# A change to a kernel

A Trainium2 kernel in Tile for eight cores. Each change is traced through the code before it is run; then its result is given, and at the end why.

## The inputs

From the reference program:

~~~python
D_MODEL = 1024
BATCH = 1
SEQ = 256
DEPTH = 2
GRID_W = 64
CTX_LEN = 256
NA_HEADS = 8
NA_HEAD_DIM = 64
NA_KH = 8
NA_KW = 16
NA_W = NA_HEADS * NA_HEAD_DIM
MLA_HEADS = 8
MLA_NOPE = 64
MLA_ROPE = 32
MLA_V = 64
MLA_Q_LORA = 256
MLA_KV_LORA = 128
MLA_OUT_W = MLA_HEADS * MLA_V
ROPE_THETA = 10000.0
Q_BLOCK = 128
MIX_W = NA_W + MLA_OUT_W
IN_COLS = 3 * NA_W + MLA_Q_LORA + MLA_KV_LORA + MLA_ROPE
SPLITS = [NA_W, 2 * NA_W, 3 * NA_W, 3 * NA_W + MLA_Q_LORA, 3 * NA_W + MLA_Q_LORA + MLA_KV_LORA]
POOL_WINDOWS = (2, 4, 8, 16)
POOL_GROUPS = len(POOL_WINDOWS)
POOL_GROUP = D_MODEL // POOL_GROUPS
FFN_DIM = 2816
N_EXPERTS = 8
TOP_K = 2
EXPERT_DIM = 3584
N_ATTN_LAYERS = (DEPTH + 1) // 2
N_POOL_LAYERS = DEPTH // 2
DEEPNORM_ALPHA = (2 * DEPTH) ** 0.25
DEEPNORM_BETA = (8 * DEPTH) ** -0.25
LN_EPS = 1e-5
RMS_EPS = 1e-6
kernel_name = 'hybrid_na_mla_pool_moe_trunk'
~~~

The reference program's inputs, by name, type and shape, before any split over the cores:

~~~text
x: bfloat16 [1, 256, 1024]
c: bfloat16 [1, 1024]
ctx: bfloat16 [1, 256, 1024]
c_ctx: bfloat16 [1024]
mod_w: bfloat16 [2, 1024, 6144]
mod_b: bfloat16 [2, 6144]
ln1_g: bfloat16 [2, 1024]
ln1_b: bfloat16 [2, 1024]
ln2_g: bfloat16 [2, 1024]
ln2_b: bfloat16 [2, 1024]
attn_w_in: bfloat16 [1, 1024, 1952]
na_rel_bias: bfloat16 [1, 8, 15, 31]
mla_q_norm: bfloat16 [1, 256]
mla_w_q_up: bfloat16 [1, 256, 768]
mla_kv_norm: bfloat16 [1, 128]
mla_w_kv_up: bfloat16 [1, 128, 1024]
attn_w_out: bfloat16 [1, 1024, 1024]
ffn_w_gate: bfloat16 [1, 1024, 2816]
ffn_w_up: bfloat16 [1, 1024, 2816]
ffn_w_down: bfloat16 [1, 2816, 1024]
pool_w: bfloat16 [1, 4, 256, 256]
pool_scale: bfloat16 [1, 1024]
moe_router: bfloat16 [1, 1024, 8]
moe_w_gate: bfloat16 [1, 8, 1024, 3584]
moe_w_up: bfloat16 [1, 8, 1024, 3584]
moe_w_down: bfloat16 [1, 8, 3584, 1024]
~~~

## The kernel

This version passes the check below. Parts that the changes do not touch are left out, as marked.

~~~python
import numpy as np
import ml_dtypes
import concourse.bass as bass
from concourse import mybir
F32 = mybir.dt.float32
BF = mybir.dt.bfloat16
I32 = mybir.dt.int32
U32 = mybir.dt.uint32
ACT = mybir.ActivationFunctionType
ALU = mybir.AluOpType
AX = mybir.AxisListType
ALL = ("core_a", "core_b", "hbm")
GROUPS = [list(range(8))]
ALPHA = 4 ** 0.25
# ... lines 15 to 30 left out
def _tables():
# ... lines 32 to 57 left out
    for q in range(256):
        qc = q % 64
        st = min(max(qc - 8, 0), 48)
        for k in range(256):
            if not (st <= k % 64 < st + 16):
                mask[q, k] = BIG
    mask = mask.reshape(2, 128, 256).transpose(1, 0, 2)
    cnt = np.zeros((8, 4, 32), np.float32)
    for g, w in enumerate((2, 4, 8, 16)):
        h = w // 2
        lo = np.clip(t - h, 0, 256)
        hi = np.clip(t + h, 0, 256)
        cnt[:, g, :] = (1.0 / (hi - lo)).reshape(8, 32)
    return tq, tk, fold, mask, cnt
def _norm_t(nc, i, ptiles, sums, pst, sb, ident, pT):
    p = ptiles[i]
    ri = sb([128, 1])
    nc.vector.reciprocal(ri[:], sums[i][:])
    nc.vector.tensor_scalar(out=p[:], in0=p[:], scalar1=ri[:], scalar2=None, op0=ALU.mult)
    ptp = pst([128, 4, 128], BF)
    for kt in range(4):
        nc.tensor.transpose(ptp[:, kt, :], p[:, 128 * kt:128 * kt + 128], ident[:])
    dst = pT[:, i // 2, :, 128 * (i % 2):128 * (i % 2) + 128]
    if i % 2:
        nc.scalar.copy(dst, ptp[:])
    else:
        nc.vector.tensor_copy(dst, ptp[:])
def kernel(tc, ins, outs):
# ... lines 86 to 89 left out
    ident_d = nc.inline_tensor(np.eye(128).astype(bf), name="ident")
    flip_d = nc.inline_tensor(np.ascontiguousarray(np.eye(128)[::-1]).astype(bf), name="flip")
    tq_d = nc.inline_tensor(tq_np, name="tq")
    tk_d = nc.inline_tensor(tk_np, name="tk")
    fold_d = nc.inline_tensor(fold_np, name="fold")
    mask_d = nc.inline_tensor(np.ascontiguousarray(mask_np).astype(bf), name="namask")
# ... lines 96 to 102 stand in the diff
        tc.sbuf_pool(name="const", bufs=1) as cp,
        tc.sbuf_pool(name="bw", bufs=1) as bp,
        tc.sbuf_pool(name="work", bufs=1) as kp,
        tc.sbuf_pool(name="moe", bufs=3) as ep,
        tc.tile_pool(name="ps", bufs=8, space=bass.MemoryType.PSUM) as ps,
        tc.manual_schedule(engines={mybir.EngineType.SP, mybir.EngineType.Activation, mybir.EngineType.DVE, mybir.EngineType.PE}),
    ):
        pid = nc.partition_id()
        uid = [0]
        early = tc.sbuf_pool(name="early", bufs=1)
        wp = early.__enter__()
        cur = [wp]
        def sb(shape, dt=F32, pool=None, name=None):
            uid[0] += 1
            return (pool or cur[0]).tile(shape, dt, name=name or f"t{uid[0]}")
# ... lines 118 to 129 stand in the diff
        nc.scalar.dma_start(out=cT[:, 0:1], in_=ins["c"].rearrange("a p -> p a"))
        nc.scalar.dma_start(out=cT[:, 1:2], in_=ins["c_ctx"][:].rearrange("(p a) -> p a", a=1))
        m0 = wp.tile([128, 2048], BF, name="m0")
# ... lines 133 to 137 left out
        ident = cp.tile([128, 128], BF, name="ident_s")
        ld(out=ident[:], in_=ident_d[:])
# ... lines 140 to 145 left out
        tkt = cp.tile([64, 64], F32, name="tkt")
        ld(out=tkt[:], in_=tk_d[bass.ds(pid, 1), :, :].rearrange("a p f -> p (a f)"))
        fold = cp.tile([64, 128], F32, name="fold_s")
# ... lines 149 to 157 left out
        def then(out_, in_):
            us = 2 * int(np.prod(out_.shape)) / 330e3
            steps.append((us, out_, in_))
        def release(us, after=None):
            if after is not None:
                jk = sb([1, 1], after.dtype, pool=kp)
                ld(out=jk[:], in_=after)
            while steps and us > 0:
                c, o_, i_ = steps.pop(0)
                ld(out=o_, in_=i_)
                us -= c
# ... lines 169 to 186 left out
        for t in range(2):
            for a_ in range(2):
                src = bass.AP(rb_, (6 - 2 * t + a_) * 31 - 48, [[1, 64], [31, 4], [1, 64]])
                then(nab[64 * a_:64 * a_ + 64, t, :].rearrange("p (a b) -> p a b", a=4), src)
        flip = cp.tile([128, 128], BF, name="flip_s")
# ... lines 192 to 206 left out
        cnt = cp.tile([128, 128], F32, name="cnt_s")
# ... lines 208 to 214 left out
        rw = bp.tile([128, 8, 8], BF, name="rw", offset=23552)
        then(rw[:], ins["moe_router"][0].rearrange("(k p) e -> p k e", p=128))
        tri = cp.tile([128, 128], BF, name="tri_s")
# ... lines 218 to 224 stand in the diff
        io512 = cp.tile([128, 512], F32, name="io512_s")
        then(io512[:], io512_d[:].to_broadcast([128, 512]))
        lnr = cp.tile([128, 2, 128], BF, name="lnr")
        for i, nm in enumerate(("ln2_g", "ln2_b")):
            then(lnr[:, i, :], ins[nm][1:2, bass.ds(pid * 128, 128)].to_broadcast([128, 128]))
        grow, brow = lnr[:, 0, :], lnr[:, 1, :]
        def load_expert(e):
            if e == 5:
                wgu = bp.tile([128, 2, 8, 448], BF, name="wgu5", offset=0)
                wd = bp.tile([128, 4, 1024], BF, name="wd5", offset=14336)
            else:
                pool_e = lp if e in (3, 4) else ep
# ... lines 237 to 243 stand in the diff
                    then(wgu[:, i, 4 * hf:4 * hf + 4, :], src[:, 4 * hf:4 * hf + 4, :])
            dsrc = ins["moe_w_down"][0, e]
            for t in range(3):
                then(wd[:, t, :], dsrc[128 * t:128 * t + 128, :])
            then(wd[64:128, 3, :], dsrc[384:448, :])
        for e in range(3):
            load_expert(e)
        ones = cp.tile([128, 128], BF, name="ones")
        nc.vector.memset(ones[:], 1.0)
        onesm = cp.tile([128, 3, 128], BF, name="onesm")
        for i, n in enumerate((1024, 256, 128)):
            nc.vector.memset(onesm[:, i, :], 1.0 / n)
        zer = cp.tile([128, 512], BF, name="zer")
        nc.gpsimd.memset(zer[:], 0.0)
        onesf = cp.tile([128, 8], F32, name="onesf")
        nc.vector.memset(onesf[:], 1.0)
        eps6 = cp.tile([128, 1], F32, name="eps6")
        nc.vector.memset(eps6[:], 1e-6)
        th = sb([128, 2])
        nc.scalar.activation(th[:], cT[:], ACT.Exp, scale=-1.0)
        nc.vector.tensor_scalar(out=th[:], in0=th[:], scalar1=1.0, scalar2=None, op0=ALU.add)
        nc.vector.reciprocal(th[:], th[:])
        sf = sb([128, 2])
        nc.vector.tensor_tensor(sf[:], th[:], cT[:], ALU.mult)
        s4 = sb([128, 4], BF)
        nc.vector.tensor_copy(s4[:, 0:2], sf[:])
        nc.vector.tensor_tensor(s4[:, 2:4], sf[:], s4[:, 0:2], ALU.subtract)
        pm = pst([128, 16, 4])
# ... lines 272 to 274 left out
        nc.scalar.copy(pmS[:], pm[:, :, 2:4])
        e1 = sb([128, 32])
        nc.vector.tensor_tensor(e1[:].rearrange("p (s b) -> p b s", s=2), pm[:, :, 0:2], pmS[:], ALU.add)
        e1r = sb([128, 8, 32])
        gather(e1[:], "R p f -> S p R f", e1r[:])
        release(6.5, after=e1[0:1, 0:1])
# ... lines 281 to 283 left out
        xo = kp.tile([128, 8, 64], BF, name="xo")
# ... lines 285 to 287 left out
        mb = sb([128, 96], pool=kp)
# ... lines 289 to 292 left out
        def lnp(i, l):
            return par[:, 16 * i + 8 * l:16 * i + 8 * l + 8]
# ... lines 295 to 304 left out
        def bc(v, n=32):
            return v.unsqueeze(2).to_broadcast([128, 8, n])
# ... lines 307 to 309 left out
        for s in range(2):
            sl = slice(32 * s, 32 * s + 32)
# ... lines 312 to 314 left out
        for s in range(2):
            sl = slice(32 * s, 32 * s + 32)
# ... lines 317 to 333 left out
        for m in range(2):
            nc.scalar.activation(sq[:, 32 * m:32 * m + 32], pq[m], ACT.Square)
        nc.scalar.activation(sq[:, 64:128], pkv, ACT.Square)
        pss = pst([128, 96])
# ... lines 338 to 342 left out
        nc.scalar.activation(rs[:], rs[:], ACT.Exp, scale=-0.5)
        trk = sb([64, 64])
        nc.vector.tensor_tensor(trk[:], pkr, tkt[:], ALU.mult)
        lat = sb([128, 192])
        pfold = pst([128, 64])
        mm(pfold[:], lhsT=fold[:], rhs=trk[:], start=True, stop=True)
        nc.scalar.copy(lat[:, 128:192], pfold[:])
        for m in range(2):
            nc.vector.scalar_tensor_tensor(lat[:, 32 * m:32 * m + 32], pq[m], gqk[:, m:m + 1], rs[:, 0:32], ALU.mult, ALU.mult)
        nc.vector.scalar_tensor_tensor(lat[:, 64:128], pkv, gqk[:, 2:3], rs[:, 32:96], ALU.mult, ALU.mult)
        e2 = sb([128, 384], BF)
        nc.vector.tensor_copy(e2[:, 0:192], lat[:])
        nc.vector.tensor_tensor(e2[:, 192:384], lat[:], e2[:, 0:192], ALU.subtract)
        xT = wp.tile([128, 8, 512], BF, name="xT")
        for t in range(4):
            px = pst([128, 8, 128], BF)
            for k in range(8):
                nc.tensor.transpose(px[:, k, :], xtok[:, t, 128 * k:128 * k + 128], ident[:])
            if t == 1:
                nc.scalar.copy(xT[:, :, 128 * t:128 * t + 128], px[:])
            else:
                nc.vector.tensor_copy(xT[:, :, 128 * t:128 * t + 128], px[:])
# ... lines 365 to 371 stand in the diff
                if k == 6:
                    nc.gpsimd.tensor_scalar(out=hT[:, k, sl], in0=xT[:, k, sl], scalar1=md[:, s, 8 + k:9 + k],
                                            scalar2=md[:, s, k:k + 1], op0=ALU.mult, op1=ALU.add)
                elif k % 4 == 3:
                    nc.scalar.activation(hT[:, k, sl], xT[:, k, sl], ACT.Identity,
                                         scale=md[:, s, 8 + k:9 + k], bias=md[:, s, k:k + 1])
                else:
                    nc.vector.tensor_scalar(out=hT[:, k, sl], in0=xT[:, k, sl], scalar1=md[:, s, 8 + k:9 + k],
                                            scalar2=md[:, s, k:k + 1], op0=ALU.mult, op1=ALU.add)
# ... lines 381 to 384 left out
        pqa = pst([64, 256])
        for k in range(8):
            mm(pqa[:], lhsT=wna[:, k, 0, :], rhs=hT[:, k, 256:512], start=(k == 0), stop=(k == 7))
        pka = pst([64, 512])
# ... lines 389 to 394 left out
        pqm = pst([128, 256])
# ... lines 396 to 401 left out
        pkn = pst([64, 512])
# ... lines 403 to 425 left out
        for t in range(2):
            sl = slice(128 * t, 128 * t + 128)
# ... lines 428 to 454 left out
        def s_trans(i, eng):
            ptp = pst([128, 4, 128], BF)
            for kt in range(4):
                nc.tensor.transpose(ptp[:, kt, :], pb[i][:, 128 * kt:128 * kt + 128], ident[:])
            dst = pT[:, i // 2, :, 128 * (i % 2):128 * (i % 2) + 128]
            if eng == "act":
                nc.scalar.copy(dst, ptp[:])
            else:
                nc.vector.tensor_copy(dst, ptp[:])
        def s_pv(h):
            v = (va, vb)[h]
            sl = slice(64 * h, 64 * h + 64)
            for kt in range(4):
                mm(po[sl, :], lhsT=v[:, kt, :], rhs=pT[:, h, kt, :], start=(kt == 0), stop=(kt == 3))
# ... lines 469 to 472 left out
        nc.scalar.copy(va[:], pva[:])
# ... lines 474 to 479 left out
        nc.scalar.copy(vb[:], pvb[:])
# ... lines 481 to 488 left out
        prS = sb([128, 80])
        nc.scalar.copy(prS[:], pr[:, :, 2])
        e1b = sb([128, 80])
# ... lines 492 to 497 stand in the diff
        s_pv(1)
        nc.vector.tensor_copy(oT[64:128, :], po[64:128, :])
        mv = sb([128, 80], pool=kp)
        def modv(l, ch):
            o = ch * 8 - 16 if l == 0 else 32 + ch * 8
# ... lines 503 to 518 stand in the diff
                for h in range(2):
                    inc += cc.remote_dma_broadcast_einops(yr_[h][:], ya[h][:].rearrange("p d f t -> p d (f t)"), remote_sem=r,
                                                          rearrange="R P S F -> S P R F")
# ... lines 522 to 546 stand in the diff
            st = sb([128, 32], name="ln_st")
# ... lines 548 to 584 stand in the diff
        gps = sb([128, 8], pool=kp)
# ... lines 586 to 597 stand in the diff
        for c in range(3):
            rows = 128 if c < 2 else 96
            pgu = pst([128, 2, 256])
            for i, w in enumerate((fg, fu)):
                for k in range(8):
                    mm(pgu[0:rows, i, :].rearrange("p (r t) -> p r t", r=8), lhsT=w[:, k, 128 * c:128 * c + rows], rhs=hv[:, k, :, :],
                       start=(k == 0), stop=(k == 7))
            t = sb([128, 256], BF, name="glu_t")
            nc.scalar.activation(t[0:rows, :], pgu[0:rows, 0, :], ACT.Silu)
            nc.vector.tensor_tensor(hid[0:rows, c, :], t[0:rows, :], pgu[0:rows, 1, :], ALU.mult)
        nc.scalar.preload_act_table_set("natural_log_exp_and_others")
        yps = ytiles()
        for f in range(8):
# ... lines 611 to 627 stand in the diff
        nc.scalar.copy(hx[:, :, 40:48], hal4[:, bass.ds(pid + 2, 1), :, 0:8].rearrange("p a f t -> p (a f) t"))
        sw = [sb([128, 8, 48]) for _ in range(4)]
        nc.vector.tensor_tensor(sw[0][:, :, 0:47], hx[:, :, 0:47], hx[:, :, 1:48], ALU.add)
        nc.vector.tensor_tensor(sw[1][:, 2:8, 0:45], sw[0][:, 2:8, 0:45], sw[0][:, 2:8, 2:47], ALU.add)
        nc.vector.tensor_tensor(sw[2][:, 4:8, 0:41], sw[1][:, 4:8, 0:41], sw[1][:, 4:8, 4:45], ALU.add)
        nc.vector.tensor_tensor(sw[3][:, 6:8, 0:33], sw[2][:, 6:8, 0:33], sw[2][:, 6:8, 8:41], ALU.add)
        av = sb([128, 8, 32])
        for g, st in enumerate((7, 6, 4, 0)):
            ci = cnt[:, 32 * g:32 * g + 32].unsqueeze(1).to_broadcast([128, 2, 32])
            nc.vector.tensor_tensor(av[:, 2 * g:2 * g + 2, :], sw[g][:, 2 * g:2 * g + 2, st:st + 32], ci, ALU.mult)
        mix = sb([128, 8, 32], BF)
        nc.vector.tensor_tensor(mix[:], av[:], hx[:, :, 8:40], ALU.subtract)
        py = pst([128, 8, 32])
        for g in range(4):
            for o in range(2):
# ... lines 643 to 649 stand in the diff
        nc.vector.tensor_tensor(h2l[:], h2[:], h2h[:], ALU.subtract)
        mid.__exit__(None, None, None)
# ... lines 652 to 657 stand in the diff
                mm(plT[:, 32 * i:32 * i + 32], lhsT=rw[:, k, :], rhs=hh[:, k, :], start=(k == 0 and i == 0), stop=(k == 7),
                   skip_group_check=True)
        lT = sb([8, 2, 16, 2])
        nc.vector.tensor_copy(lT[:].rearrange("e i p j -> e (i p j)"), plT[:])
        h2s = sb([16, 2, 1024], BF)
        pht = [pst([16, 1024], BF) for _ in range(2)]
        plg = pst([16, 2, 8])
# ... lines 665 to 719 stand in the diff
        mm(prk[:, 0:8], lhsT=tri[:], rhs=msk[:, 0:8], start=True, stop=True)
        mm(prk[:, 8:16], lhsT=tri[:], rhs=msk[:, 8:16], start=True, stop=False)
        mm(prk[:, 8:16], lhsT=ones[:], rhs=msk[:, 0:8], start=False, stop=True)
        cnti = sb([1, 8], I32)
        nc.vector.tensor_scalar(out=cnti[:], in0=prk[0:1, 16:24], scalar1=48.0, scalar2=None, op0=ALU.max)
        rks = sb([128, 16])
        nc.vector.tensor_tensor(rks[:], prk[:, 0:16], msk[:], ALU.mult)
        ysl = mp.tile([128, 8, 768], BF, name="ysl", bufs=1)
        hse = [mp.tile([128, 8, 256], BF, name=f"hse{b}", bufs=1) for b in range(2)]
        hid2 = [mp.tile([128, 4, 256], BF, name=f"hid2{b}", bufs=1) for b in range(2)]
# ... lines 730 to 739 stand in the diff
        off = sb([128, 9])
        nc.vector.memset(off[:, 0:1], 0.0)
        nc.vector.tensor_tensor_scan(off[:, 1:9], onesf[:, 0:8], nb[:], 0.0, ALU.mult, ALU.add)
        offi = sb([1, 8], I32)
        nc.vector.tensor_copy(offi[:], off[0:1, 0:8])
        pos = sb([128, 2, 8])
        nc.vector.tensor_tensor(pos[:], prk[:, 0:16].rearrange("p (j e) -> p j e", j=2),
                                off[:, 0:8].unsqueeze(1).to_broadcast([128, 2, 8]), ALU.add)
        nc.gpsimd.tensor_tensor(pos[:], pos[:], msk[:].rearrange("p (j e) -> p j e", j=2), ALU.mult)
        yps.append(pst([128, 2, 256]))
        ET = mybir.EngineType
# ... lines 751 to 763 stand in the diff
            for b in bs:
                for f in range(2):
                    for j in range(2):
                        mm(pgu[b][:, f, :].shape_from_register(spe), lhsT=h2t[:, j, 256 * b + 128 * f:256 * b + 128 * f + 128],
                           rhs=st[:, j, :].shape_from_register(spe), start=(j == 0), stop=(j == 1))
                nc.scalar.activation(hse[e % 2][:, 2 * b:2 * b + 2, :].shape_from_register(sac), pgu[b][:].shape_from_register(sac), ACT.Copy)
        def gate_up(e, spe):
            for c in range(4):
                lo, c0 = (0, 128 * c) if c < 3 else (64, 320)
                for i in range(2):
                    for k in range(8):
# ... lines 775 to 782 stand in the diff
                    mm(yps[f // 2][:, f % 2, :].shape_from_register(spe), lhsT=wts[e][1][:, c, 128 * f:128 * f + 128],
                       rhs=hid2[e % 2][:, c, :].shape_from_register(spe), start=(c == 0 and f % 2 == 0), stop=(c == 3), skip_group_check=True)
        def y_out(e):
            if e == 0:
                o_d = o_a = 0
            else:
                o_d = rload(offi[0:1, e:e + 1], ET.DVE, 0, 512)
                o_a = rload(offi[0:1, e:e + 1], ET.Activation, 0, 512)
# ... lines 791 to 796 stand in the diff
            for q in range(2):
                for r in range(8):
# ... lines 799 to 804 stand in the diff
        for e in range(8):
            if e + 1 < 8:
                select(e + 1)
            gate_up(e, sp[e][0])
            if e == 7:
                nc.scalar.preload_act_table_set("natural_log_exp_and_others")
            if e + 1 < 8:
                sp[e + 1] = counts(e + 1)
                gather_e(e + 1, *sp[e + 1], range(3))
            down(e, sp[e][0], 0)
# ... lines 815 to 843 stand in the diff
            for j in range(2):
                nc.tensor.transpose(pG[:, q, 128 * j:128 * j + 128], gsl[:, j, 128 * q:128 * q + 128], ident[:])
# ... lines 846 to 870 stand in the diff
        nc.vector.tensor_reduce(tot[:], ssr[:].rearrange("p r f -> p f r"), AX.X, ALU.add)
        nc.vector.tensor_scalar(out=tot[:], in0=tot[:], scalar1=1.0 / 1024.0, scalar2=None, op0=ALU.mult)
        msq = sb([128, 2])
        nc.vector.tensor_tensor(msq[:], tot[:, 0:2], tot[:, 0:2], ALU.mult)
        rstd = sb([128, 2])
        nc.vector.scalar_tensor_tensor(rstd[:], tot[:, 2:4], 1e-5, msq[:], ALU.add, ALU.subtract)
        nc.scalar.activation(rstd[:], rstd[:], ACT.Ln)
        nc.scalar.activation(rstd[:], rstd[:], ACT.Exp, scale=-0.5)
        xf = sb([128, 2, 128], BF)
        for j in range(2):
            nc.vector.scalar_tensor_tensor(rt[:, j, :], rt[:, j, :], tot[:, j:j + 1], grow[:], ALU.subtract, ALU.mult)
        for j in range(2):
            nc.vector.scalar_tensor_tensor(xf[:, j, :], rt[:, j, :], rstd[:, j:j + 1], brow[:], ALU.mult, ALU.add)
        xr = mp.tile([128, 2, 8, 128], BF, name="xr", bufs=1)
        gather(xf[:], "R p j f -> S p j R f", xr[:])
        nc.sync.dma_start(out=out[0].rearrange("(p j) f -> p j f", j=2), in_=xr[:].rearrange("p j r f -> p j (r f)"))
        mt.__exit__(None, None, None)
        late.__exit__(None, None, None)
~~~

## The check

Each version is built for the chip and then run in the instruction-level simulator with its race detector on. The run must end, and the outputs must be finite and agree with the reference within bounds. A version can fail by a data race, a semaphore race, a deadlock, NaN or inf, wrong values, a read of memory that it has not written, or a refusal by the build. The simulator fills memory that was never written with NaN and refuses most reads of bytes that still belong to an earlier tile. Tile gives a tile its slot at its first write; tiles of one tag take their slots in the order in which the code first writes them, while other ready work may be reordered; a deadlock over slots is found when the kernel is built.

## Change 1, to the kernel above

~~~diff
--- before.py
+++ after.py
@@ -96,7 +96,7 @@
     cnt_d = nc.inline_tensor(np.ascontiguousarray(np.broadcast_to(cnt_np.reshape(8, 1, 128), (8, 128, 128))), name="cnt")
     tri_d = nc.inline_tensor(np.triu(np.ones((128, 128))).astype(bf), name="tri")
     id8_d = nc.inline_tensor(np.eye(8, dtype=np.float32), name="id8")
-    io8_d = nc.inline_tensor(np.tile(np.arange(8, dtype=np.float32), (16, 1)), name="io8")
+    io8_d = nc.inline_tensor(np.tile(np.arange(8, dtype=np.float32), (128, 1)), name="io8")
     io256_d = nc.inline_tensor(np.arange(1, 257).astype(bf).reshape(1, 256), name="io256")
     io512_d = nc.inline_tensor(np.arange(1, 513, dtype=np.float32).reshape(1, 512), name="io512")
     with (
@@ -118,12 +118,19 @@
         def pst(shape, dt=F32):
             return ps.tile(shape, dt, name="g")
         mm = nc.tensor.matmul
-        def gather(send, pat, recv, alltoall=False):
+        def gather(send, pat, recv, alltoall=False, mid=None):
             with tc.collective(replica_groups=GROUPS, shared_outs=[recv], sems=1) as cc:
                 (r,) = cc.sems
                 kw = {"rearrange": pat} if alltoall else {"repeat": pat}
                 inc = cc.remote_dma_broadcast_einops(recv, send, remote_sem=r, **kw)
+                if mid is not None:
+                    mid()
                 cc.wait_inc(r, inc, acquire=[recv])
+        def warm(n):
+            if n:
+                wt = pst([128, 512])
+                for _ in range(n):
+                    mm(wt[:], lhsT=ones[:], rhs=zer[:], start=True, stop=True)
         ld = nc.sync.dma_start
         nc.scalar.preload_act_table_set("natural_log_exp_and_others")
         cT = sb([128, 2], BF)
@@ -218,7 +225,7 @@
         then(tri[:], tri_d[:])
         id8 = cp.tile([8, 8], F32, name="id8_s")
         then(id8[:], id8_d[:])
-        io8 = cp.tile([16, 8], F32, name="io8_s")
+        io8 = cp.tile([128, 8], F32, name="io8_s")
         then(io8[:], io8_d[:])
         io256 = cp.tile([128, 256], BF, name="io256_s")
         then(io256[:], io256_d[:].to_broadcast([128, 256]))
@@ -237,7 +244,7 @@
                 wgu = pool_e.tile([128, 2, 8, 448], BF, name="wgu")
                 wd = pool_e.tile([128, 4, 1024], BF, name="wd")
             wts[e] = (wgu, wd)
-            nc.gpsimd.memset(wd[0:64, 3, :], 0.0)
+            nc.vector.memset(wd[0:64, 3, :], 0.0)
             for i, nm in enumerate(("moe_w_gate", "moe_w_up")):
                 src = ins[nm][0, e].rearrange("(k p) c -> p k c", p=128)
                 for hf in range(2):
@@ -365,7 +372,7 @@
         hT = wp.tile([128, 8, 512], BF, name="hT")
         lg = sb([128, 8, 384], BF)
         gather(e2[:], "R p f -> S p R f", lg[:])
-        release(18.0, after=e2[0:1, 383:384])
+        release(11.5, after=e2[0:1, 383:384])
         for s in range(2):
             for k in range(8):
                 sl = slice(256 * (1 - s), 256 * (1 - s) + 256)
@@ -492,6 +499,7 @@
         nc.vector.tensor_tensor(e1b[:], pr[:, :, 0], prS[:], ALU.add)
         e1br = sb([128, 8, 80], pool=kp)
         gather(e1b[:], "R p f -> S p R f", e1br[:])
+        release(4.0, after=e1b[0:1, 0:1])
         s_pv(0)
         s_trans(3, "act")
         nc.vector.tensor_copy(oT[0:64, :], po[0:64, :])
@@ -503,16 +511,17 @@
             return mv[:, o:o + 8]
         def ytiles():
             return [pst([128, 2, 256]) for _ in range(4)]
-        def rs_send(yps, us):
+        def rs_send(yps, us, gv):
             ya = [cur[0].tile([128, 8, 4, 32], BF, name=f"ysend{h}") for h in range(2)]
             yr_ = [cur[0].tile([128, 8, 128], BF, name=f"yrecv{h}") for h in range(2)]
             for b in range(4):
                 src = yps[b][:].rearrange("p f (d t) -> p d f t", d=8)
                 dst = ya[b // 2][:, :, 2 * (b % 2):2 * (b % 2) + 2, :]
                 if b % 2:
-                    nc.scalar.copy(dst, src)
+                    for f in range(2):
+                        nc.scalar.activation(dst[:, :, f, :], src[:, :, f, :], ACT.Copy, scale=gv[:, 2 * b + f:2 * b + f + 1])
                 else:
-                    nc.vector.tensor_copy(dst, src)
+                    nc.vector.tensor_tensor(dst, src, gv[:, 2 * b:2 * b + 2].unsqueeze(1).unsqueeze(3).to_broadcast([128, 8, 2, 32]), ALU.mult)
             with tc.collective(replica_groups=GROUPS, shared_outs=[yr_[0][:], yr_[1][:]], sems=1) as cc:
                 (r,) = cc.sems
                 inc = 0
@@ -522,25 +531,30 @@
                 cc.wait_inc(r, inc, acquire=[yr_[0][:], yr_[1][:]])
             release(us, after=ya[1][0:1, 0, 0, 0:1])
             return yr_
-        def rs_sum(yr_):
-            py = pst([128, 8, 32])
+        def rs_sum(yr_, xa):
+            ps_ = [pst([128, 4, 32]) for _ in range(2)]
+            for h in range(2):
+                for i in range(2):
+                    mm(ps_[h][:], lhsT=ident[:], rhs=xa[:, 4 * h:4 * h + 4, i, :], start=(i == 0), stop=False)
+            warm(4)
             for h in range(2):
                 for r in range(8):
-                    mm(py[:, 4 * h:4 * h + 4, :].rearrange("p f t -> p (f t)"), lhsT=ident[:], rhs=yr_[h][:, r, :], start=(r == 0), stop=(r == 7))
-            return py
+                    mm(ps_[h][:].rearrange("p f t -> p (f t)"), lhsT=ident[:], rhs=yr_[h][:, r, :], start=False, stop=(r == 7))
+            return ps_
         def fuse(gain, beta, sc, sh):
             gb = sb([128, 2, 8], pool=kp)
             nc.gpsimd.tensor_tensor(gb[:, 0, :], gain, sc, ALU.mult)
             nc.gpsimd.tensor_tensor(gb[:, 1, :], beta, sc, ALU.mult)
             nc.gpsimd.tensor_tensor(gb[:, 1, :], gb[:, 1, :], sh, ALU.add)
             return gb
-        def layernorm(xa, py, gv, gain, beta, gb, dst):
-            r = sb([128, 8, 32], name="ln_r")
-            nc.vector.tensor_tensor(r[:], py[:], bc(gv), ALU.mult)
-            nc.vector.tensor_tensor(r[:], r[:], xa, ALU.add)
+        def layernorm(rp, gain, beta, gb, dst, keep):
             r2 = sb([128, 8, 2, 32], BF, name="ln_r2")
-            nc.scalar.activation(r2[:, :, 1, :], r[:], ACT.Square)
-            nc.vector.tensor_copy(r2[:, :, 0, :], r[:])
+            for h in range(2):
+                sl = slice(4 * h, 4 * h + 4)
+                nc.scalar.activation(r2[:, sl, 1, :], rp[h], ACT.Square)
+            for h in range(2):
+                sl = slice(4 * h, 4 * h + 4)
+                nc.vector.tensor_copy(r2[:, sl, 0, :], rp[h])
             pstat = pst([128, 2, 32])
             for k in range(8):
                 mm(pstat[:], lhsT=onesm[:, 0, :], rhs=r2[:, k, :, :], start=(k == 0), stop=(k == 7))
@@ -548,37 +562,48 @@
             nc.scalar.activation(st[:], pstat[:, 0, :], ACT.Square)
             var = sb([128, 32], name="ln_var")
             nc.vector.scalar_tensor_tensor(var[:], pstat[:, 1, :], 1e-5, st[:], ALU.add, ALU.subtract)
+            mean = sb([128, 32], name="ln_mean")
+            nc.vector.tensor_copy(mean[:], pstat[:, 0, :])
             nc.scalar.activation(var[:], var[:], ACT.Ln)
             nc.scalar.activation(var[:], var[:], ACT.Exp, scale=-0.5)
-            mean = pstat[:, 0, :].unsqueeze(1).to_broadcast([128, 8, 32])
             rstd = var[:].unsqueeze(1).to_broadcast([128, 8, 32])
+            r = sb([128, 8, 32], name="ln_r")
             rg = sb([128, 8, 32], name="ln_rg")
-            nc.vector.tensor_tensor(r[:], r[:], mean, ALU.subtract)
+            for h in range(2):
+                sl = slice(4 * h, 4 * h + 4)
+                nc.vector.tensor_tensor(r[:, sl, :], rp[h], mean[:].unsqueeze(1).to_broadcast([128, 4, 32]), ALU.subtract)
             nc.vector.tensor_tensor(rg[:], r[:], bc(gb[:, 0, :]), ALU.mult)
             nc.vector.tensor_tensor(rg[:], rg[:], rstd, ALU.mult)
             nc.vector.tensor_tensor(dst, rg[:], bc(gb[:, 1, :]), ALU.add)
             xn = sb([128, 8, 32], pool=kp)
+            xb = sb([128, 8, 2, 32], BF, pool=kp) if keep else None
             def rest():
-                nc.gpsimd.tensor_tensor(xn[:], r[:], rstd, ALU.mult)
+                tc.keep_in_program_order(nc.gpsimd.tensor_tensor(xn[:], r[:], rstd, ALU.mult))
                 nc.gpsimd.tensor_tensor(xn[:], xn[:], bc(gain), ALU.mult)
                 nc.gpsimd.tensor_tensor(xn[:], xn[:], bc(beta), ALU.add)
                 nc.gpsimd.tensor_scalar(out=xn[:], in0=xn[:], scalar1=ALPHA, scalar2=None, op0=ALU.mult)
-            return xn, rest
+                if keep:
+                    nc.gpsimd.tensor_copy(xb[:, :, 0, :], xn[:])
+                    nc.gpsimd.tensor_tensor(xb[:, :, 1, :], xn[:], xb[:, :, 0, :], ALU.subtract)
+            return xn, xb, rest
         yps = ytiles()
         for f in range(8):
             mm(yps[f // 2][:, f % 2, :], lhsT=wo[:, 128 * f:128 * f + 128], rhs=oT[:], start=True, stop=True)
-        xa0 = sb([128, 8, 32], pool=kp)
-        nc.gpsimd.tensor_scalar(out=xa0[:], in0=xo[:, :, 0:32], scalar1=ALPHA, scalar2=None, op0=ALU.mult)
+        nc.vector.tensor_reduce(mv[:], e1br[:].rearrange("p r f -> p f r"), AX.X, ALU.add)
+        nc.vector.tensor_tensor(mv[:], mv[:], mb[:, 16:96], ALU.add)
+        xa0 = sb([128, 8, 2, 32], BF, pool=kp)
+        xa0f = sb([128, 8, 32])
+        nc.gpsimd.tensor_scalar(out=xa0f[:], in0=xo[:, :, 0:32], scalar1=ALPHA, scalar2=None, op0=ALU.mult)
+        nc.gpsimd.tensor_copy(xa0[:, :, 0, :], xa0f[:])
+        nc.gpsimd.tensor_tensor(xa0[:, :, 1, :], xa0f[:], xa0[:, :, 0, :], ALU.subtract)
         early.__exit__(None, None, None)
         late = tc.sbuf_pool(name="late", bufs=2, reuse_waits="tile")
         lp = late.__enter__()
         mid = tc.sbuf_pool(name="mid", bufs=1, reuse_waits="tile")
         cur[0] = mid.__enter__()
-        for e in (3, 4, 5):
+        for e in (3, 4):
             load_expert(e)
-        yr0 = rs_send(yps, 6.0)
-        nc.vector.tensor_reduce(mv[:], e1br[:].rearrange("p r f -> p f r"), AX.X, ALU.add)
-        nc.vector.tensor_tensor(mv[:], mv[:], mb[:, 16:96], ALU.add)
+        yr0 = rs_send(yps, 6.0, modv(0, 2))
         gb0 = fuse(lnp(0, 0), lnp(1, 0), modv(0, 4), modv(0, 3))
         gb1 = fuse(lnp(2, 0), lnp(3, 0), modv(1, 1), modv(1, 0))
         gb2 = fuse(lnp(0, 1), lnp(1, 1), modv(1, 4), modv(1, 3))
@@ -586,12 +611,18 @@
         nc.gpsimd.tensor_tensor(gps[:], modv(1, 2), par[:, 64:72], ALU.mult)
         g2o = kp.tile([128, 1], F32, name="g2o")
         nc.gpsimd.tensor_copy(g2o[:], modv(1, 5)[:, bass.ds(pid, 1)])
+        g2d = kp.tile([128, 2, 128], BF, name="g2d")
+        g2f = sb([128, 128])
+        nc.gpsimd.tensor_scalar(out=g2f[:], in0=ident[:], scalar1=g2o[:], scalar2=None, op0=ALU.mult)
+        nc.gpsimd.tensor_copy(g2d[:, 0, :], g2f[:])
+        nc.gpsimd.tensor_tensor(g2d[:, 1, :], g2f[:], g2d[:, 0, :], ALU.subtract)
+        g2row = kp.tile([128, 128], F32, name="g2row")
         h1 = sb([128, 8, 32], BF)
-        xa1, rest1 = layernorm(xa0[:], rs_sum(yr0), modv(0, 2), lnp(0, 0), lnp(1, 0), gb0, h1[:])
+        xa1, xb1, rest1 = layernorm([t_[:] for t_ in rs_sum(yr0, xa0)], lnp(0, 0), lnp(1, 0), gb0, h1[:], True)
         nc.scalar.preload_act_table_set("silu_and_others")
         h1g = sb([128, 8, 256], BF)
-        gather(h1[:].rearrange("p f t -> p (f t)"), "R p f -> S p R f", h1g[:])
-        rest1()
+        gather(h1[:].rearrange("p f t -> p (f t)"), "R p f -> S p R f", h1g[:], mid=rest1)
+        warm(8)
         release(12.0, after=h1[0:1, 0, 0:1])
         hv = h1g[:].rearrange("p r (f t) -> p f r t", f=8)
         hid = sb([128, 3, 256], BF)
@@ -611,17 +642,20 @@
             for c in range(3):
                 rows = 128 if c < 2 else 96
                 mm(yps[f // 2][:, f % 2, :], lhsT=fd[0:rows, c, 128 * f:128 * f + 128], rhs=hid[0:rows, c, :], start=(c == 0), stop=(c == 2))
-        yr1 = rs_send(yps, 6.5)
+        yr1 = rs_send(yps, 6.5, modv(0, 5))
+        pg2 = pst([128, 128])
+        for i in range(2):
+            mm(pg2[:], lhsT=ones[:], rhs=g2d[:, i, :], start=(i == 0), stop=(i == 1))
+        nc.vector.tensor_copy(g2row[:], pg2[:])
         hx = sb([128, 8, 48])
-        xa2, rest2 = layernorm(xa1[:], rs_sum(yr1), modv(0, 5), lnp(2, 0), lnp(3, 0), gb1, hx[:, :, 8:40])
+        xa2, _, rest2 = layernorm([t_[:] for t_ in rs_sum(yr1, xb1)], lnp(2, 0), lnp(3, 0), gb1, hx[:, :, 8:40], False)
         e6 = sb([128, 8, 16], BF)
         nc.scalar.copy(e6[:, :, 0:8], hx[:, :, 8:16])
         nc.vector.tensor_copy(e6[:, :, 8:16], hx[:, :, 32:40])
         hal = sb([128, 10, 128], BF)
         nc.vector.memset(hal[:, 0, :], 0.0)
         nc.vector.memset(hal[:, 9, :], 0.0)
-        gather(e6[:].rearrange("p f t -> p (f t)"), "R p f -> S p R f", hal[:, 1:9, :])
-        rest2()
+        gather(e6[:].rearrange("p f t -> p (f t)"), "R p f -> S p R f", hal[:, 1:9, :], mid=rest2)
         release(11.0, after=e6[0:1, 0, 0:1])
         hal4 = hal[:].rearrange("p s (f t) -> p s f t", f=8)
         nc.vector.tensor_copy(hx[:, :, 0:8], hal4[:, bass.ds(pid, 1), :, 8:16].rearrange("p a f t -> p (a f) t"))
@@ -643,7 +677,10 @@
                 for k in range(2):
                     mm(py[:, 2 * g + o, :], lhsT=pw[:, g, k, 128 * o:128 * o + 128], rhs=mix[:, 2 * g + k, :], start=(k == 0), stop=(k == 1))
         h2 = sb([128, 8, 32])
-        ax2, rest3 = layernorm(xa2[:], py, gps[:], lnp(0, 1), lnp(1, 1), gb2, h2[:])
+        rp2 = sb([128, 8, 32])
+        nc.vector.tensor_tensor(rp2[:], py[:], bc(gps[:]), ALU.mult)
+        nc.vector.tensor_tensor(rp2[:], rp2[:], xa2[:], ALU.add)
+        ax2, ax2b, rest3 = layernorm([rp2[:, 0:4, :], rp2[:, 4:8, :]], lnp(0, 1), lnp(1, 1), gb2, h2[:], True)
         h2h = sb([128, 8, 32], BF, pool=kp)
         nc.scalar.copy(h2h[:], h2[:])
         h2l = sb([128, 8, 32], BF, pool=kp)
@@ -652,6 +689,7 @@
         mt = tc.sbuf_pool(name="mt", bufs=1, reuse_waits="tile")
         mp = mt.__enter__()
         cur[0] = mp
+        load_expert(5)
         plT = pst([8, 64])
         for k in range(8):
             for i, hh in enumerate((h2h, h2l)):
@@ -665,55 +703,55 @@
         for j in range(2):
             for i in range(2):
                 mm(plg[:, j, :], lhsT=lT[:, i, :, j], rhs=id8[:], start=(i == 0), stop=(i == 1))
+        nc.scalar.preload_act_table_set("silu_and_others")
         for j in range(2):
             for k in range(8):
                 nc.tensor.transpose(pht[j][:, 128 * k:128 * k + 128], h2h[:, k, j::2], ident[:])
         nc.scalar.copy(h2s[:, 0, :], pht[0][:])
         lg2 = sb([16, 2, 8])
         nc.vector.tensor_copy(lg2[:], plg[:])
-        top = sb([16, 2, 8])
-        tix = sb([16, 2, 8], U32)
-        for j in range(2):
-            nc.vector.max(top[:, j, :], lg2[:, j, :])
-        for j in range(2):
-            nc.vector.max_index(tix[:, j, :], top[:, j, :], lg2[:, j, :])
-        w12 = sb([16, 2, 2])
-        nc.vector.tensor_tensor(w12[:, :, 1:2], top[:, :, 1:2], top[:, :, 0:1], ALU.subtract)
-        nc.scalar.activation(w12[:, :, 1:2], w12[:, :, 1:2], ACT.Exp)
-        nc.scalar.copy(h2s[:, 1, :], pht[1][:])
-        tif = sb([16, 2, 2])
+        nc.vector.tensor_copy(h2s[:, 1, :], pht[1][:])
+        h2t = mp.tile([128, 2, 1024], BF, name="h2t", bufs=1)
+        lgl = mp.tile([128, 2, 8], F32, name="lgl", bufs=1)
+        ax2r = mp.tile([128, 8, 2, 32], BF, name="ax2r", bufs=1)
+        with tc.collective(replica_groups=GROUPS, shared_outs=[h2t[:], lgl[:], ax2r[:]], sems=3) as cc:
+            r0, r1, r2 = cc.sems
+            i1 = cc.remote_dma_broadcast_einops(lgl[:], lg2[:], remote_sem=r1, repeat="R p j e -> S (R p) j e")
+            i0 = cc.remote_dma_broadcast_einops(h2t[:], h2s[:], remote_sem=r0, repeat="R p j f -> S (R p) j f")
+            rest3()
+            cc.wait_inc(r1, i1, acquire=[lgl[:]])
+            cc.wait_inc(r0, i0, acquire=[h2t[:]])
+            i2 = cc.remote_dma_broadcast_einops(ax2r[:], ax2b[:].rearrange("p f i t -> p f (i t)"), remote_sem=r2,
+                                                rearrange="R p S t -> S p R t", strict_dest=False)
+            cc.wait_inc(r2, i2, acquire=[ax2r[:]])
+        release(100, after=h2s[0:1, 0, 0:1])
+        top = sb([128, 2, 8])
+        tix = sb([128, 2, 8], U32)
+        for j in range(2):
+            nc.vector.max(top[:, j, :], lgl[:, j, :])
+        for j in range(2):
+            nc.vector.max_index(tix[:, j, :], top[:, j, :], lgl[:, j, :])
+        tif = sb([128, 2, 2])
         nc.vector.tensor_copy(tif[:], tix[:, :, 0:2])
-        eq = sb([16, 2, 2, 8])
+        eq = sb([128, 2, 2, 8])
         for i in range(2):
-            nc.vector.tensor_tensor(eq[:, i, :, :], io8[:].unsqueeze(1).to_broadcast([16, 2, 8]),
-                                    tif[:, :, i:i + 1].to_broadcast([16, 2, 8]), ALU.is_equal)
-        nc.vector.tensor_scalar(out=w12[:, :, 0:1], in0=w12[:, :, 1:2], scalar1=1.0, scalar2=None, op0=ALU.add)
-        nc.vector.reciprocal(w12[:, :, 0:1], w12[:, :, 0:1])
-        nc.vector.tensor_tensor(w12[:, :, 1:2], w12[:, :, 1:2], w12[:, :, 0:1], ALU.mult)
-        nc.scalar.preload_act_table_set("silu_and_others")
-        gts = sb([16, 2, 8])
-        for i in range(2):
-            nc.vector.tensor_tensor(eq[:, i, :, :], eq[:, i, :, :], w12[:, :, i:i + 1].to_broadcast([16, 2, 8]), ALU.mult)
-        nc.vector.tensor_tensor(gts[:], eq[:, 0, :, :], eq[:, 1, :, :], ALU.add)
-        h2t = mp.tile([128, 2, 1024], BF, name="h2t", bufs=1)
-        gal = mp.tile([128, 2, 8], F32, name="gal", bufs=1)
-        ax2r = mp.tile([128, 8, 32], F32, name="ax2r", bufs=1)
-        with tc.collective(replica_groups=GROUPS, shared_outs=[h2t[:], gal[:], ax2r[:]], sems=3) as cc:
-            r0, r1, r2 = cc.sems
-            i0 = cc.remote_dma_broadcast_einops(h2t[:], h2s[:], remote_sem=r0, repeat="R p j f -> S (R p) j f")
-            i1 = cc.remote_dma_broadcast_einops(gal[:], gts[:], remote_sem=r1, repeat="R p j e -> S (R p) j e")
-            cc.wait_inc(r0, i0, acquire=[h2t[:]])
-            cc.wait_inc(r1, i1, acquire=[gal[:]])
-            rest3()
-            i2 = cc.remote_dma_broadcast_einops(ax2r[:], ax2[:], remote_sem=r2, rearrange="R p S t -> S p R t")
-            cc.wait_inc(r2, i2, acquire=[ax2r[:]])
-        release(100, after=gts[0:1, 0, 0:1])
+            nc.vector.tensor_tensor(eq[:, i, :, :], io8[:].unsqueeze(1).to_broadcast([128, 2, 8]),
+                                    tif[:, :, i:i + 1].to_broadcast([128, 2, 8]), ALU.is_equal)
+        msk = sb([128, 16], BF)
+        nc.vector.tensor_tensor(msk[:].rearrange("p (j e) -> p j e", j=2), eq[:, 0, :, :], eq[:, 1, :, :], ALU.add)
+        gal = sb([128, 2, 8])
+        w12 = sb([128, 2, 2])
+        def gate_weights():
+            nc.vector.tensor_tensor(w12[:, :, 1:2], top[:, :, 1:2], top[:, :, 0:1], ALU.subtract)
+            nc.scalar.activation(w12[:, :, 1:2], w12[:, :, 1:2], ACT.Sigmoid)
+            nc.vector.tensor_scalar(out=w12[:, :, 0:1], in0=w12[:, :, 1:2], scalar1=-1.0, scalar2=1.0, op0=ALU.mult, op1=ALU.add)
+            for i in range(2):
+                nc.vector.tensor_tensor(eq[:, i, :, :], eq[:, i, :, :], w12[:, :, i:i + 1].to_broadcast([128, 2, 8]), ALU.mult)
+            nc.vector.tensor_tensor(gal[:], eq[:, 0, :, :], eq[:, 1, :, :], ALU.add)
         pgu = [pst([128, 2, 256]) for _ in range(4)]
         yps = [pst([128, 2, 256]) for _ in range(3)]
         for t_ in pgu + yps:
             mm(t_[:].rearrange("p a b -> p (a b)"), lhsT=ones[:], rhs=zer[:], start=True, stop=True)
-        msk = sb([128, 16], BF)
-        nc.vector.tensor_scalar(out=msk[:], in0=gal[:].rearrange("p j e -> p (j e)"), scalar1=0.0, scalar2=None, op0=ALU.is_gt)
         prk = pst([128, 24])
         mm(prk[:, 16:24], lhsT=ones[:], rhs=msk[:, 0:8], start=True, stop=False)
         mm(prk[:, 16:24], lhsT=ones[:], rhs=msk[:, 8:16], start=False, stop=True)
@@ -730,10 +768,12 @@
         sil = [mp.tile([128, 256], BF, name=f"sil{b}", bufs=1) for b in range(2)]
         for b in range(2):
             nc.gpsimd.memset(hid2[b][0:64, 3, :], 0.0)
+            nc.gpsimd.memset(sil[b][:], 0.0)
         sel = [mp.tile([128, 2, 256], BF, name=f"sel{b}", bufs=1) for b in range(2)]
         def select(e):
+            eng = nc.vector if e < 2 else nc.gpsimd
             for j in range(2):
-                nc.vector.tensor_scalar(out=sel[e % 2][:, j, :], in0=io256[:], scalar1=rks[:, 8 * j + e:8 * j + e + 1], scalar2=None, op0=ALU.is_equal)
+                eng.tensor_scalar(out=sel[e % 2][:, j, :], in0=io256[:], scalar1=rks[:, 8 * j + e:8 * j + e + 1], scalar2=None, op0=ALU.is_equal)
         select(0)
         nb = sb([128, 8])
         nc.vector.tensor_copy(nb[:], prk[:, 16:24])
@@ -751,13 +791,16 @@
         why = "counts of 256 tokens"
         def rload(ap, eng, lo, hi):
             return nc.values_load(ap, engines=[eng], min_val=lo, max_val=hi, skip_runtime_bounds_check_because=why)
+        sil_sh = {}
         def counts(e):
             n_pe = rload(cnti[0:1, e:e + 1], ET.PE, 48, 256)
             n_act = rload(cnti[0:1, e:e + 1], ET.Activation, 48, 256)
             spe = nc.tensor.shape_register(e)
             nc.tensor.move_shape([spe], [[(1, n_pe)]])
             sac = nc.scalar.shape_register(e)
-            nc.scalar.move_shape([sac], [[(1, n_act), (256, 2)]])
+            ssl = nc.scalar.shape_register(8 + e)
+            nc.scalar.move_shape([sac, ssl], [[(1, n_act), (256, 2)], [(1, n_act)]])
+            sil_sh[e] = ssl
             return spe, sac
         def gather_e(e, spe, sac, bs):
             st = sel[e % 2]
@@ -775,8 +818,18 @@
                         mm(pgu[c][:, i, :].shape_from_register(spe), lhsT=wts[e][0][:, i, k, c0:c0 + 128],
                            rhs=hse[e % 2][:, k, :].shape_from_register(spe), start=(k == 0), stop=(k == 7))
                 s = sil[c % 2]
-                nc.scalar.activation(s[lo:128, :], pgu[c][lo:128, 0, :], ACT.Silu)
+                nc.scalar.activation(s[lo:128, :].shape_from_register(sil_sh[e]), pgu[c][lo:128, 0, :].shape_from_register(sil_sh[e]), ACT.Silu)
                 nc.vector.tensor_tensor(hid2[e % 2][lo:128, c, :], s[lo:128, :], pgu[c][lo:128, 1, :], ALU.mult)
+                if c == 0 and e:
+                    y_out(e - 1)
+                    if e < 3:
+                        load_expert(e + 5)
+                        release(100)
+                    if e == 7:
+                        send_half(0)
+                if c == 0 and not e:
+                    gate_weights()
+                    combine_matrix()
         def down(e, spe, part):
             for f in range(8):
                 for c in ((0, 1, 2), (3,))[part]:
@@ -791,6 +844,23 @@
             for b in range(2):
                 nc.vector.tensor_copy(ysl[:, 2 * b:2 * b + 2, bass.ds(o_d, 256)], yps[b][:])
                 nc.scalar.copy(ysl[:, 4 + 2 * b:6 + 2 * b, bass.ds(o_a, 256)], yps[2 + b][:])
+        gsl = mp.tile([128, 2, 512], BF, name="gsl", bufs=1)
+        def combine_matrix():
+            pr2 = sb([128, 2, 4])
+            nc.vector.tensor_reduce(pr2[:, :, 0:1], pos[:], AX.X, ALU.max)
+            nc.vector.tensor_reduce(pr2[:, :, 1:2], pos[:], AX.X, ALU.add)
+            nc.vector.tensor_tensor(pr2[:, :, 1:2], pr2[:, :, 1:2], pr2[:, :, 0:1], ALU.subtract)
+            gq = sb([128, 2, 8])
+            nc.vector.tensor_tensor(gq[:], pos[:], pr2[:, :, 0:1].to_broadcast([128, 2, 8]), ALU.is_equal)
+            nc.vector.tensor_tensor(gq[:], gq[:], gal[:], ALU.mult)
+            nc.vector.tensor_reduce(pr2[:, :, 2:3], gq[:], AX.X, ALU.add)
+            nc.vector.tensor_reduce(pr2[:, :, 3:4], gal[:], AX.X, ALU.add)
+            nc.vector.tensor_tensor(pr2[:, :, 3:4], pr2[:, :, 3:4], pr2[:, :, 2:3], ALU.subtract)
+            gs2 = mp.tile([128, 2, 512], BF, name="gs2", bufs=1)
+            for j in range(2):
+                nc.gpsimd.tensor_scalar(out=gsl[:, j, :], in0=io512[:], scalar1=pr2[:, j, 0:1], scalar2=pr2[:, j, 2:3], op0=ALU.is_equal, op1=ALU.mult)
+                nc.gpsimd.tensor_scalar(out=gs2[:, j, :], in0=io512[:], scalar1=pr2[:, j, 1:2], scalar2=pr2[:, j, 3:4], op0=ALU.is_equal, op1=ALU.mult)
+                nc.gpsimd.tensor_tensor(gsl[:, j, :], gsl[:, j, :], gs2[:, j, :], ALU.add)
         ysm = [None, None]
         def sum_half(h):
             ysm[h] = pst([128, 2, 128])
@@ -799,6 +869,11 @@
                     mm(ysm[h][:, q, :], lhsT=hse[h][:, r, 128 * q:128 * q + 128], rhs=ident[:], start=(r == 0), stop=(r == 7))
         def send_half(h):
             gather(ysl[:, :, 256 * h:256 * h + 256], "R p S x -> S p R x", hse[h][:], alltoall=True)
+        ax2t = mp.tile([128, 2, 2, 128], BF, name="ax2t", bufs=1)
+        for i in range(2):
+            for j in range(2):
+                nc.gpsimd.tensor_copy(ax2t[:, i, j, :].rearrange("p (r q) -> p r q", r=8),
+                                      ax2r[:, :, i, :].rearrange("p r (q j) -> p r j q", j=2)[:, :, j, :])
         sp = {0: counts(0)}
         gather_e(0, *sp[0], range(4))
         mm(yps[3][:].rearrange("p a b -> p (a b)"), lhsT=ones[:], rhs=zer[:], start=True, stop=True)
@@ -815,29 +890,7 @@
             if e + 1 < 8:
                 gather_e(e + 1, *sp[e + 1], (3,))
             down(e, sp[e][0], 1)
-            y_out(e)
-            if e == 6:
-                send_half(0)
-            if e == 0:
-                pr2 = sb([128, 2, 4])
-                nc.vector.tensor_reduce(pr2[:, :, 0:1], pos[:], AX.X, ALU.max)
-                nc.vector.tensor_reduce(pr2[:, :, 1:2], pos[:], AX.X, ALU.add)
-                nc.vector.tensor_tensor(pr2[:, :, 1:2], pr2[:, :, 1:2], pr2[:, :, 0:1], ALU.subtract)
-                gq = sb([128, 2, 8])
-                nc.vector.tensor_tensor(gq[:], pos[:], pr2[:, :, 0:1].to_broadcast([128, 2, 8]), ALU.is_equal)
-                nc.vector.tensor_tensor(gq[:], gq[:], gal[:], ALU.mult)
-                nc.vector.tensor_reduce(pr2[:, :, 2:3], gq[:], AX.X, ALU.add)
-                nc.vector.tensor_reduce(pr2[:, :, 3:4], gal[:], AX.X, ALU.add)
-                nc.vector.tensor_tensor(pr2[:, :, 3:4], pr2[:, :, 3:4], pr2[:, :, 2:3], ALU.subtract)
-                gsl = mp.tile([128, 2, 512], BF, name="gsl", bufs=1)
-                gs2 = mp.tile([128, 2, 512], BF, name="gs2", bufs=1)
-                for j in range(2):
-                    nc.gpsimd.tensor_scalar(out=gsl[:, j, :], in0=io512[:], scalar1=pr2[:, j, 0:1], scalar2=pr2[:, j, 2:3], op0=ALU.is_equal, op1=ALU.mult)
-                    nc.gpsimd.tensor_scalar(out=gs2[:, j, :], in0=io512[:], scalar1=pr2[:, j, 1:2], scalar2=pr2[:, j, 3:4], op0=ALU.is_equal, op1=ALU.mult)
-                    nc.gpsimd.tensor_tensor(gsl[:, j, :], gsl[:, j, :], gs2[:, j, :], ALU.add)
-            if e < 2:
-                load_expert(e + 6)
-                release(100)
+        y_out(7)
         send_half(1)
         pG = pst([128, 4, 256], BF)
         for q in range(4):
@@ -846,25 +899,29 @@
         gm = mp.tile([128, 4, 256], BF, name="gm", bufs=1)
         nc.vector.tensor_copy(gm[:], pG[:])
         yT = mp.tile([128, 4, 128], BF, name="yT", bufs=1)
+        g2r = g2row[:].unsqueeze(1).to_broadcast([128, 2, 128])
+        prt = [pst([128, 128]) for _ in range(2)]
+        for j in range(2):
+            for i in range(2):
+                mm(prt[j][:], lhsT=ax2t[:, i, j, :], rhs=ident[:], start=(i == 0), stop=False)
         sum_half(0)
-        nc.vector.tensor_copy(yT[:, 0:2, :], ysm[0][:])
+        nc.vector.tensor_tensor(yT[:, 0:2, :], ysm[0][:], g2r, ALU.mult)
+        for j in range(2):
+            for q in range(2):
+                mm(prt[j][:], lhsT=gm[:, q, 128 * j:128 * j + 128], rhs=yT[:, q, :], start=False, stop=False)
+        warm(2)
         sum_half(1)
-        nc.scalar.copy(yT[:, 2:4, :], ysm[1][:])
-        pyf = pst([128, 2, 8, 16])
-        for st in range(4):
-            mm(pyf[:].rearrange("p j r q -> p (j r q)"), lhsT=yT[:, st, :], rhs=gm[:, st, :], start=(st == 0), stop=(st == 3))
-        rb = sb([128, 2, 8, 16], BF)
-        nc.vector.scalar_tensor_tensor(rb[:], pyf[:], g2o[:], ax2r[:].rearrange("p r (q j) -> p j r q", j=2), ALU.mult, ALU.add)
-        prt = pst([128, 2, 128], BF)
-        for j in range(2):
-            nc.tensor.transpose(prt[:, j, :], rb[:, j, :, :].rearrange("p r q -> p (r q)"), ident[:])
+        nc.vector.tensor_tensor(yT[:, 2:4, :], ysm[1][:], g2r, ALU.mult)
+        for j in range(2):
+            for q in range(2, 4):
+                mm(prt[j][:], lhsT=gm[:, q, 128 * j:128 * j + 128], rhs=yT[:, q, :], start=False, stop=(q == 3))
         rt = sb([128, 2, 128])
-        nc.vector.tensor_copy(rt[:], prt[:])
         sst = sb([128, 4])
         sjk = sb([128, 2, 128])
         for j in range(2):
+            nc.vector.tensor_scalar(out=rt[:, j, :], in0=prt[j][:], scalar1=1.0, scalar2=0.0, op0=ALU.mult, op1=ALU.add, accum_out=sst[:, j:j + 1])
+        for j in range(2):
             nc.scalar.activation(sjk[:, j, :], rt[:, j, :], ACT.Square, accum_out=sst[:, 2 + j:3 + j])
-        nc.vector.tensor_reduce(sst[:, 0:2], rt[:], AX.X, ALU.add)
         ssr = sb([128, 8, 4])
         gather(sst[:], "R p f -> S p R f", ssr[:])
         tot = sb([128, 4])
~~~

### Trace

1. Hunks in order.
- `io8_d` grows to 128 rows. `gather` gains `mid`. `warm(n)` takes one "g" bank.
- `io8` tile becomes [128, 8]. The `wd` memset moves from Pool to DVE.
- `release(18.0)` becomes 11.5, and a 4.0 follows e1b.
- `rs_send` scales by `gv`. `rs_sum` fills two banks and adds a hi/lo residual.
- `layernorm` takes `rp` and gains `mean`, `xb`, `keep`. `mv` and `xa0` move up.
- `load_expert(5)` moves behind the mid exit. `g2d`, `g2row`, `pg2`, `rp2` are new.
- The router sends logits (`lgl`), and every core computes top-2, `msk` and `gal` itself.
- `sil` is zeroed and Silu runs at a register shape. `select` goes to Pool from e=2. `y_out`, `load_expert` and `send_half(0)` move into `gate_up`.
- The tail adds the residual and combines directly into `prt[j]`.

2. Can the DVE memset in `load_expert` deadlock? DVE follows program order, so it may not wait on its own later instructions or on work held behind them.
- Experts 0 to 2 take fresh ep slots.
- Experts 3 and 4 lie in `late`, opened after `early.__exit__`. Every early tile's last access, the xa0f copies included, is traced before.
- Expert 5 lies at bw offsets 0..14336 and 14336..22528. At its new place all FFN and `pw` matmuls stand earlier, and `rw` starts at 23552.
- Expert 6 is loaded at e=1, c=0 and needs expert 0's slot, last read by `down(0, .., 1)`, already issued. Expert 7 at e=2 needs expert 1's slot, last read in `down(1, .., 1)`.
No wait points forward.

3. Are weights still traced before use? Releases before attention fall from 24.5 to 18 us of queued bytes. An expert is 5.56 + 2.78 = 8.3 us. The printed steps ahead of the experts (nab, rw, tri, id8, io and lnr tiles) are small, and lines 169 to 186, 192 to 206 and 208 to 214 are left out. By the FFN 6.5+11.5+4+6+12 = 40 us are released, and `release(100, after=h2s...)` drains everything before expert 0. The attention-side margin rests partly on unseen lines; nothing printed breaks it.

4. `rs_send`: the src is [128, 8, 2, 32], and `gv[:, 2b:2b+2]` becomes [128,1,2,1] and broadcasts. On DVE that is one PSUM and one SBUF input, which is legal. For b=1 ACT scales by columns 2 and 3, for b=3 by 6 and 7, matching feature block 2b+f. `mv` is now reduced before this call from `e1br`, whose wait stands in the earlier gather, so `modv(0, 2)` (columns 0..8) is written.

5. `rs_sum`: do the open groups damage each other? By the Trainium skill's PSUM page a start clears the written bits of one whole bank over its quadrants. `ps_[0]` and `ps_[1]` are separate tiles, hence separate banks, and `warm` starts in a third. Each group has one start, at i=0. Slots: yps 4 + pg2 1 + ps_ 2 + wt 1 = 8, and yps frees upon copies that precede. It fits without a cycle.

6. `layernorm`: ACT squares `rp[h]` and DVE copies it from the same bank; Tile orders same-bank pairs of two engines. The subtraction takes `rp[h]` in PSUM and `mean` in SBUF, so one PSUM input; the new copy of `mean` is what makes this legal. `rest` reads `r` and `var` on Pool before the next layernorm traces writes to tags `ln_r` and `ln_var`, so the reuse waits for it. Inside `mid` it touches neither the send nor the receive buffer.

7. Residual: `xb` holds hi and lo, `xb1` goes to the second `rs_sum`, and `xa2` stays F32 for `rp2`. `ax2b` is sent with S = f and t = (i t) = 64 elements into `ax2r` [128,8,2,32]. The row is 64 contiguous elements on both sides, with `strict_dest=False` for the differing rank. How the builder treats that flag is not visible.

8. Routing: row 16R+p, column j is token 32R+2p+j. `h2t` and `lgl` use the same `(R p)`. Sigmoid(top2−top1) equals e/(1+e), and 1 minus it is the first weight, as before. `msk` is taken from `eq` before `gate_weights` scales `eq` in place. `gal` is first read in `combine_matrix`, called right after `gate_weights`. Sigmoid may need another table set; by the skill the compiler's pass inserts a load where one is missing.

9. Silu: does `hid2` read unwritten `s`? Silu writes n of 256 columns, then DVE reads all 256. `nc.gpsimd.memset(sil[b][:], 0.0)` covers the rest, and the zero matmuls cover whole pgu banks. Columns past n of `hid2` are finite and `down` reads only n through spe. `sil_sh[e]` is set in `counts(e)` before `gate_up(e)`. The shape `[(1, n)]` fits one free dim. ACT now uses shape registers 0..15; the Trainium skill does not state a count, so a refusal there stays possible.

10. `y_out(e-1)` at c=0 of `gate_up(e)`: yps is complete after `down(e-1, .., 1)`, and the next overwrite, `down(e, .., 0)`, comes after. At e=1 it drains expert 0; at e=7 expert 6; `y_out(7)` follows the loop. Order per ysl half stays on one engine, so each tail is overwritten by the next expert.

`send_half(0)` comes after `y_out(6)`. Slots total 512 and expert 7 has at most 256, so its offset is at least 256 and half 0 is final. Its receive buffer `hse[0]` last served `gate_up(6)`; expert 7 uses `hse[1]`. `shared_outs` names the buffer for the peers.

11. Pool `select(e)`, e ≥ 2, writes `sel[e % 2]`, last read by expert e−2's gather, already traced. The operands are all SBUF. `ax2t` copies are SBUF to SBUF too.

12. Tail: `pg2` = ones^T·g2d puts g2[n] in every row, and `ysm` is [slot, feature], so multiplying by `g2r` is right. `gm[:, q, 128j..]` is [slot, token], and `prt[j]` becomes [token, feature]. `ax2t[:, i, j, (r q)]` transposed through `ident` gives token row 16r+q, matching row order. One start per `prt` bank; the last stop is at q=3. The banks pG, prt×2, ysm×2 and wt are 6, taken from pgu and yps as they free. `accum_out` with multiply by 1 and add 0 gives the row sum; ACT fills columns 2 and 3 of `sst`.

13. Space: kp gains about 3 KiB (`xb` twice, g2d, g2row) and mp about 1 KiB; the total cannot be formed from the printed lines.

14. Weighing: no traced fault remains. Residual risks are the shape-register index, `strict_dest`, space and the smaller release. The riskiest new access is the full-width read of `sil` and pgu after a partial Silu, closed by the `sil` memset and the zero matmuls. The forecast is a pass.

Verdict before the run: it passes the check (chance of passing: 76 in 100).

### Result

The version deadlocked.

~~~text
concourse.bass_interp.DeadlockException: Deadlock detected!
Core 0, ins I-1184, BassTilePoolBoundary (release boundary of pool mid) from kernel.py::688 deadlocked waiting for instruction I-1246, InstTensorTensor from kernel.py::581 to complete in instruction I-1184
Core 0, ins I-1184, BassTilePoolBoundary (release boundary of pool mid) from kernel.py::688 deadlocked waiting for instruction I-2921, BassTileRelease from test.py::544 to start in instruction I-1184
Core 0, ins I-1184, BassTilePoolBoundary (release boundary of pool mid) from kernel.py::688 deadlocked waiting for instruction I-2919, BassTileRelease from test.py::544 to start in instruction I-1184
Core 0, ins I-1185, BassTilePoolBoundary (alloc boundary of pool mt) from kernel.py::690 deadlocked waiting for instruction I-1184, BassTilePoolBoundary (release boundary of pool mid) from kernel.py::688 to start in instruction I-1185
Core 0, ins I-1209, InstTensorCopy from kernel.py::699 deadlocked waiting for instruction I-1185, BassTilePoolBoundary (alloc boundary of pool mt) from kernel.py::690 to complete in instruction I-1209
Core 0, ins I-1214, InstMatmult from kernel.py::705 deadlocked waiting for instruction I-1209, InstTensorCopy from kernel.py::699 to complete in instruction I-1214
Core 0, ins I-1214, InstMatmult from kernel.py::705 deadlocked waiting for instruction I-1185, BassTilePoolBoundary (alloc boundary of pool mt) from kernel.py::690 to complete in instruction I-1214
Core 0, ins I-1215, InstMatmult from kernel.py::705 deadlocked waiting for instruction I-1209, InstTensorCopy from kernel.py::699 to complete in instruction I-1215
Core 0, ins I-1215, InstMatmult from kernel.py::705 deadlocked waiti
~~~

## Trying a fix

Boundary I-1184 (line 688, `mid.__exit__`) waits for I-1246, line 581, the first Pool operation of `rest()`. The third layernorm's `r` and `var` lie in `mid`, but `rest3()` stands after the exit, inside the router collective. Unpinned, that Pool operation could run ahead. The change wrapped it in `tc.keep_in_program_order`, so it stays behind the sends of `lg2` and `h2s`. These lie in `mt`, whose boundary I-1185 (690) waits for I-1184: a circle. I-1209 (699, the `lT` copy) and the matmuls at 705 only follow it; the message is cut there. A repair must put the last reads of `mid` ahead of its exit. Moving `rest3()` there keeps the pin; `rest1` and `rest2` already run inside `mid`, and `xn` and `xb` lie in `kp`.

~~~diff
--- before.py
+++ after.py
@@ -686,4 +686,5 @@
         h2l = sb([128, 8, 32], BF, pool=kp)
         nc.vector.tensor_tensor(h2l[:], h2[:], h2h[:], ALU.subtract)
+        rest3()
         mid.__exit__(None, None, None)
         mt = tc.sbuf_pool(name="mt", bufs=1, reuse_waits="tile")
@@ -719,5 +720,4 @@
             i1 = cc.remote_dma_broadcast_einops(lgl[:], lg2[:], remote_sem=r1, repeat="R p j e -> S (R p) j e")
             i0 = cc.remote_dma_broadcast_einops(h2t[:], h2s[:], remote_sem=r0, repeat="R p j f -> S (R p) j f")
-            rest3()
             cc.wait_inc(r1, i1, acquire=[lgl[:]])
             cc.wait_inc(r0, i0, acquire=[h2t[:]])
~~~

With `rest3()` before the exit, the pinned Pool operation has only earlier producers, so I-1184 can start, then I-1185 and the sends. No tile is added or enlarged, and `ax2b` in `kp` is still written before its send. What remains is a fault hidden behind this one: in the later expert loop, the Sigmoid table, the shape registers or the tail. None shows in the printed lines, so a pass is likelier than not. Chance of passing: 80 in 100.

The patched version passed the check.

The run confirms that calling `rest3()` ahead of the exit breaks the circle; the patched version was not run on a chip. The printed part of the message does not show what I-1246 itself waits for. That it is held behind the two sends is read from the code, where the pin and the place of the call put it. That I-1209 and the matmuls at 705 "only follow it" is wrong: the matmuls fill `plg`, `lg2` is copied from `plg`, and the send of `lg2` needs that copy, so they lie on one path of the circle. It is a cure and keeps the pin. It gives up the change's order at this place: the pinned Pool work now stands ahead of the two router sends. "A repair must put the last reads of `mid` ahead of its exit" is too strict: tiles in a longer-lived pool would also do.

## Why change 1 failed

The deciding rule comes from the message: the release boundary of a pool waits for every access to that pool's tiles, wherever the code makes them. Before the change `rest3()` also stood after the exit. Pool is not in `manual_schedule(engines=...)` and nothing pinned the read, so it could be ordered ahead of the boundary.

On a chip. The build stops while the instructions are being ordered, so no program exists and nothing reaches a chip.

The trace in hindsight. Step 6 went wrong: "`rest` reads `r` and `var` on Pool before the next layernorm traces writes to tags". That holds for `rest1` and `rest2`. After the third `layernorm` none follows. The step checked tag reuse and not the pool's close.

No step mentions `tc.keep_in_program_order`, although the hunk adds it in front of the first `rest` instruction. Of the `layernorm` hunk, step 1 lists `rp`, `mean`, `xb` and `keep` only. Its "`mv` and `xa0` move up" is also wrong for `xa0`, which stays behind the `wo` matmuls and becomes a hi/lo pair; the deadlock does not turn on that.

Step 2's "No wait points forward" was tested for the DVE memset in `load_expert` and, of the pools that close, covers `early` alone. The mid boundary is the wait that does point forward.

The printed code showed it: `cur[0] = mid.__enter__()`, `r = sb([128, 8, 32], name="ln_r")` without `pool=kp`, the exit, `cur[0] = mp`, the two sends of mt tiles, then `rest3()`. The arithmetic of step 3 recounts correctly, and so does the 3 KiB for kp in step 13. Its "about 1 KiB" for mp counts `ax2t` but not the 0.5 KiB that the removed `rb` gives back, so the net gain is about 0.5 KiB.

The residual risks of step 14, namely the shape-register index, `strict_dest`, space and the smaller release, did not show as faults: the patched version keeps all four and passes.

To carry over. When a change pins a deferred instruction to program order, check which pool owns each tile it reads or writes. If that pool closes before the call, check whether anything that the instruction is now held behind needs, directly or through its producers, memory whose allocation waits for that close.
